# A change to a kernel

A Trainium2 kernel in raw Bass. Each change is traced through the code before it is run; then its result is given, and at the end why.

## The inputs

From the reference program:

~~~python
D_MODEL = 2048
BATCH = 1
SEQ = 256
DEPTH = 2
CTX_LEN = 256
GRID_W = 64
Q_BLOCK = 128
ROPE_THETA = 10000.0
EPS = 1e-6
GQA_HEADS = 8
GQA_KV_HEADS = 2
GQA_GROUP = GQA_HEADS // GQA_KV_HEADS
GQA_HEAD_DIM = 128
GQA_WIDTH = GQA_HEADS * GQA_HEAD_DIM
MLA_HEADS = 8
MLA_NOPE_DIM = 128
MLA_ROPE_DIM = 64
MLA_QK_DIM = MLA_NOPE_DIM + MLA_ROPE_DIM
MLA_V_DIM = 128
MLA_Q_RANK = 512
MLA_KV_RANK = 512
MLA_WIDTH = MLA_HEADS * MLA_V_DIM
D_MIX = GQA_WIDTH + MLA_WIDTH
IN_SIZES = (GQA_WIDTH, GQA_KV_HEADS * GQA_HEAD_DIM, GQA_KV_HEADS * GQA_HEAD_DIM, GQA_WIDTH,
            MLA_Q_RANK, MLA_KV_RANK, MLA_ROPE_DIM, MLA_WIDTH)
D_IN = GQA_WIDTH + 2 * GQA_KV_HEADS * GQA_HEAD_DIM + GQA_WIDTH + MLA_Q_RANK + MLA_KV_RANK + MLA_ROPE_DIM + MLA_WIDTH
D_POOL = D_MODEL // 2
D_ATTN = D_MODEL // 2
D_MIX_2 = D_POOL + D_ATTN
POOL_WINDOWS = (2, 4, 8, 16)
N_POOL_GROUPS = len(POOL_WINDOWS)
POOL_GROUP = D_POOL // N_POOL_GROUPS
DIFF_HEAD_DIM = 64
ROPE_BASE = 10000.0
def setup_inputs(seed=0):
    out = dict(first_inputs(seed))
    for name, value in second_inputs(seed + 1).items():
        if name != "x":
            out[name + "_2"] = value
    return out
def setup_inputs(seed=0):
    import zlib
    import numpy as np
    out = dict(_drawn_inputs(seed))
    spreads = {}
    factors = {'ctx': 3.554,
     'b_ada': 8.0,
     'norm_g': 8.0,
     'q_gain': 8.0,
     'k_gain': 8.0,
     'cq_gain': 8.0,
     'ckv_gain': 8.0,
     'w_uq': 3.374,
     'norm_w_2': 3.827,
     'pool_scale_2': 5.988,
     'q_norm_w_2': 8.0,
     'k_norm_w_2': 8.0,
     'lambda_q1_2': 3.451,
     'lambda_k1_2': 8.0,
     'lambda_k2_2': 7.483,
     'subln_w_2': 35.187}
    for name, (base, spread) in spreads.items():
        noise = np.random.default_rng([zlib.crc32(name.encode()), seed]).standard_normal(out[name].shape)
        drawn = base * np.exp(spread * noise) if base else spread * noise
        out[name] = __import__('jax').numpy.asarray(drawn.astype(out[name].dtype))
    for name, factor in factors.items():
        out[name] = (out[name] * factor).astype(out[name].dtype)
    return out
~~~

## The kernel

This version passes the check below. Parts that the changes do not touch are left out, as marked.

~~~python
from contextlib import ExitStack
import numpy as np
import concourse.bass as bass
from concourse import mybir
P = 128
D = 2048
KC = D // P
S = 256
T = 2 * S
HEADS = 8
HD = 128
KV_HEADS = 2
GQA_GROUP = HEADS // KV_HEADS
RANK = 512
RC = RANK // P
LAYERS = 4
EPS = 1e-6
GRID_W = 64
WINDOWS = (2, 4, 8, 16)
PAD = 8
# ... lines 21 to 23 left out
KS = 4
GF = 256
ADA_UNIT = 2048
ADA_ROWS = 3 * D // P
ADA_BLOCKS = 3 * D // 512
ADA_FIRST = 8
# ... lines 30 to 33 left out
ADA_ORDER = (0, 4, 1, 5, 2, 6, 3, 7, 8, 9, 10, 11)
# ... lines 35 to 42 left out
LAT = slice(S, T)
ALL = slice(0, T)
def lam_init(layer):
    return 0.8 - 0.6 * float(np.exp(-0.3 * layer))
def plan_phases():
    phases = []
    at = dict.fromkeys(("slot", "group", "fd", "fa", "tfull", "ada", "sq", "ms", "root", "apply", "head", "kroot",
                        "knorm", "att", "qk", "sub", "perm", "step", "xsq"), 0)
    def add(kind, **kw):
        ph = dict(kind=kind, at=dict(at), **kw)
        phases.append(ph)
        return ph
    def linear(name, layer, pairs, toks, mode, evac, dst, ada=0, sync=False, heads=None, att=None, sub=None,
# ... lines 56 to 59 left out
        at["group"] += 2 * pairs
        at["ada"] += ada
        at["sq"] += sum(1 for h in range(2 * pairs) if squares(name, h))
        if evac in ("copy", "res"):
            at["fd"] += 2 * pairs
        else:
# ... lines 66 to 73 stand in the diff
        steps = [(h, q0 + qt * P, nk) for h in range(HEADS)
                 for q0, nk in ([(S, T), (0, S)] if both else [(S, T)]) for qt in range(S // P)]
        a = dict(steps=steps, comps=comps, scale=scale, at0=at["att"], qk0=at["qk"], layer=layer, wide=wide)
        assert wide or len(steps) + 1 <= slots
# ... lines 78 to 105 stand in the diff
        if layer < 2:
            linear("q", layer, 2, toks, "feat", "copy", "Q", heads=q_heads, ahead=5, ada=2)
            linear("kv", layer, 1, ALL, "kv", "copy", "KV", ada=1, heads=all_stages({0: ("q", 3), 1: ("k", 0)}))
            att = attention(layer, 1, HD ** -0.5, 34, both)
            att["first"] = at["slot"]
            linear("cq", layer, 1, toks, "feat", "copy", "C", att=att, ada=1)
# ... lines 112 to 138 left out
        else:
# ... lines 140 to 146 left out
            linear("pool_v", layer, 2, toks, "feat", "copy", "Q", ada=ada, att=att)
            add("mix", layer=layer, att=att)
            at["slot"] += 2
            at["group"] += 4
            at["fd"] += 4
            linear("pool_g", layer, 2, toks, "feat", "gate", "Q", ada=ada, att=att)
# ... lines 153 to 166 stand in the diff
def squares(name, group):
    return name in ("q", "k") or (name == "kv" and group == 0)
def build(nc, dram, out):
# ... lines 170 to 172 left out
    with ctx:
        cursor = [(nc.sbuf_base + 31) // 32 * 32]
        def place(name, shape, dt=F32, at=None):
            words = int(np.prod(shape[1:]))
            if at is None:
                at = cursor[0]
                cursor[0] += (words * 4 + 31) // 32 * 32
                assert cursor[0] <= nc.sbuf_usable_end, (name, cursor[0])
            return nc.alloc_sbuf_tensor_at(name, shape, dt, offset=at)
        h_base = cursor[0]
        hh = place("h_high", [P, KC, T], F32R)
        hl = place("h_low", [P, KC, T], F32R)
# ... lines 185 to 189 left out
        xT = place("x_residual", [P, KC, T])
# ... lines 191 to 198 left out
        Q = place("mix_a", [P, HEADS, T])
        G = place("mix_b", [P, HEADS, T])
# ... lines 201 to 206 left out
        tmp = place("tmp", [P, 6, T])
# ... lines 208 to 210 left out
        adaT = place("ada", [P, LAYERS * ADA_ROWS, 4])
        adaB = place("ada_bias", [P, LAYERS * ADA_ROWS])
        mod_scale = place("mod_scale", [P, KC, 2])
        consts = place("consts", [P, 6, P])
        ONES, ONES64, IDENT = consts[:, 0, :], consts[:, 1, :], consts[:, 2, :]
# ... lines 216 to 218 left out
        ropeB = place("rope_mla", [P, 2, S])
        pool_v = place("pool_values", [P, 2, PAD + S + PAD])
        pool_s = place("pool_sums", [P, 2, PAD + S + PAD])
        pool_edge = place("pool_edge", [P, 4, 2, 2, PAD])
        cols = place("gain_cols", [P, N_COLS])
        sel = place("select", [P, 4])
# ... lines 225 to 230 stand in the diff
        M = ctx.enter_context(nc.psum_tensor("products", [P, 4, 512], F32))
        SC = ctx.enter_context(nc.psum_tensor("scores", [P, 2, 512], F32))
        B = ctx.enter_context(nc.psum_tensor("turned", [P, 512], F32))
        AD = ctx.enter_context(nc.psum_tensor("modulation", [P, 512], F32))
        def sem(name):
            return ctx.enter_context(nc.semaphore(name))
        raw_landed = [sem(f"raw_landed{i}") for i in range(RAW)]
        ada_landed = [sem(f"ada_landed{i}") for i in range(ADA_RING)]
        high_done, low_done = sem("high_done"), sem("low_done")
        slot_used = sem("slot_used")
        freed_act, freed_dve = sem("freed_act"), sem("freed_dve")
        squared = sem("squared")
        t_free = sem("t_free")
        ada_used, ada_rowed = sem("ada_used"), sem("ada_rowed")
        ada_col, ada_ready = sem("ada_col"), sem("ada_ready")
        sq_done, ms_done, root_done = sem("sq_done"), sem("ms_done"), sem("root_done")
# ... lines 247 to 252 stand in the diff
        turn_perm, turned = sem("turn_perm"), sem("turned")
        sc_done, max_done, exp_done, p_done = sem("sc_done"), sem("max_done"), sem("exp_done"), sem("p_done")
        tr_done, pt_done, o_done, o_read = sem("tr_done"), sem("pt_done"), sem("o_done"), sem("o_read")
        sub_sq, sub_sum, sub_root, sub_normed = sem("sub_sq"), sem("sub_sum"), sem("sub_root"), sem("sub_normed")
        y_high, y_low = sem("y_high"), sem("y_low")
        pooled, mix_done = sem("pooled"), sem("mix_done")
        cond_in = sem("cond_in")
        const_in, x_in, x_out, rope_in = sem("const_in"), sem("x_in"), sem("x_out"), sem("rope_in")
        cond_zero, cond_ready, lam_sum, lam_exp = sem("cond_zero"), sem("cond_ready"), sem("lam_sum"), sem("lam_exp")
        ends = {e: sem(f"phase_end_{e}") for e in ("pe", "act", "dve")}
        own_act, own_dve, own_pool = sem("own_act"), sem("own_dve"), sem("own_pool")
        block = ctx.enter_context(nc.Block())
        N_CONST = 16 * (len(SMALL) - 1)
        X_IN = {0: 32, 1: 64, 2: 96, 3: 112}
# ... lines 267 to 277 left out
        def columns_ready(layer, parts):
            return ADA_FIRST if layer == 0 and parts == 2 else \
                ADA_FIRST + ADA_SPANS.index((layer, parts - 1)) + 1
# ... lines 281 to 284 left out
        for ph in PH:
# ... lines 286 to 295 left out
        for ph in PH:
# ... lines 297 to 306 left out
        PARTS, n_parts = [], 0
        for ph in PH:
# ... lines 309 to 311 left out
            elif ph.get("ranks"):
                n_parts += RC
        def rank_places(ph):
            name = ph["ranks"]
            if name == "cq":
# ... lines 317 to 322 stand in the diff
            if u < OPEN_UNITS:
                place = ada_w[:, u % 4, :] if u % 4 < 2 else \
# ... lines 325 to 327 left out
        def split_beside(pi, t, split):
            beside = {5: {3: 1, 5: 2, 7: 3, 10: 4, 13: 5}, 3: {3: 1, 7: 2, 11: 3}}[PH[pi + 1]["ahead"]]
            if t in beside:
                split(PH[pi + 1]["at"]["slot"] + beside[t])
# ... lines 332 to 387 left out
            def step(ins):
                ins.then_inc(own_pool, 1)
                own_n[0] += 1
            def own():
                pool.wait_ge(own_pool, own_n[0])
# ... lines 393 to 402 left out
                    pool.wait_ge(freed_dve, 2 + ph["at"]["fd"] + n_tile // 2 + 1)
# ... lines 404 to 420 left out
                    pool.wait_ge(pooled, 8 * (ph["layer"] - 2) + n_tile + 1)
# ... lines 422 to 424 left out
        def _(act):
# ... lines 426 to 438 left out
            def mean_and_root(mean, root, src, inv):
                nc.scalar.activation(mean, src, ACT.Identity, scale=inv, bias=eps_col[:, 0:1])
                return nc.scalar.activation(root, src, ACT.Sqrt, scale=inv, bias=eps_col[:, 0:1])
# ... lines 442 to 449 left out
            def rank_side(ph, k):
# ... lines 451 to 455 left out
                if k == 0:
                    act.wait_ge(t_free, 1 + at["tfull"])
                    act.wait_ge(ada_col, ADA_FIRST + span_of(at["ada"])[0])
                    for t in range(RC):
                        if t >= 2:
                            act.wait_ge(ms_done, at["ms"] + t - 1)
                        nc.scalar.activation(tmp[:, sq + t % 2, 0:w], raw_c[:, t, :], ACT.Square).then_inc(sq_done, 1)
                if k == 1:
                    act.wait_ge(ms_done, at["ms"] + RC)
                    mean_and_root(tmp[:, mean, 0:w], tmp[:, root, 0:w], sums[:, 0:w], 1.0 / RANK).then_inc(root_done, 1)
                if k == 3:
                    for t in range(RC):
                        act.wait_ge(scaled, at["apply"] + t + 1)
                        nc.scalar.copy(high_c[:, t, :], raw_c[:, t, :]).then_inc(part_high, 1)
            def shift_chunk(layer, t, done):
                r, c = layer * ADA_ROWS + t, 2 * (layer // 2)
# ... lines 472 to 480 stand in the diff
                    row_copy(2 * c + 1, 8 * c + 8)
                    if c == 0:
                        act.wait_ge(x_in, 16)
                        act.wait_ge(ends["dve"], 1)
                        for t in range(KC):
# ... lines 486 to 493 stand in the diff
                        if k == 7:
                            evac(0, 0)
                        high(k)
                high(8)
                evac(0, 1)
# ... lines 499 to 559 left out
            for name in SMALL[1:]:
                dst = lamv if name == "lambdas" else places[name].ap()
                act.dma_start(dst, dram[name]).then_inc(const_in, 16)
            act.dma_start(xT[:, :, :], dram["x0"]).then_inc(x_in, 16)
            for pi, ph in enumerate(PH):
                at, kind = ph["at"], ph["kind"]
                handed_over(pi, act)
                if kind == "start":
# ... lines 568 to 570 left out
                    act.wait_ge(const_in, N_CONST)
                    act.wait_ge(lam_sum, 1)
# ... lines 573 to 596 stand in the diff
                    def evac(i, j):
                        half = (par0 + j) % 2
# ... lines 599 to 604 stand in the diff
                        act.wait_ge(t_free, at["tfull"] + 2 * i + j + 1)
                        nc.scalar.activation(tmp[:, 0:2, 0:n], M[:, 2 * half:2 * half + 2, 0:n],
# ... lines 607 to 638 left out
                elif kind == "ysplit":
# ... lines 640 to 642 left out
                    else:
                        act.wait_ge(x_out, 16 * layer)
                        act.dma_start(xT[:, :, LAT], dram["x_scratch"]).then_inc(x_in, 16)
                        if layer < 3:
                            act.dma_start(xT[:, :, 0:S], dram["ctx2"]).then_inc(x_in, 16)
                    for t in range(2 * HEADS):
                        src = (Q if t < HEADS else G)[:, t % HEADS, ph["toks"]]
                        nc.scalar.copy(hh[:, t, ph["toks"]], src).then_inc(y_high, 1)
                        split_beside(pi, t, high)
                    if layer == 1:
# ... lines 653 to 662 stand in the diff
                    nc.scalar.drain().then_inc(ends["act"], 1)
            act.wait_ge(x_out, 16 * LAYERS)
        @block.vector
        def _(dve):
            own_n = [0]
            def step(ins):
                ins.then_inc(own_dve, 1)
                own_n[0] += 1
            def own():
                dve.wait_ge(own_dve, own_n[0])
            def low(n):
# ... lines 674 to 701 left out
            def inverse_root(r, v, begun=False):
                if not begun:
                    inverse_begin(r, v)
                own()
                step(nc.vector.scalar_tensor_tensor(v, v, -0.5, r, ALU.mult, ALU.mult))
                own()
                return nc.vector.scalar_tensor_tensor(r, v, 1.5, r, ALU.add, ALU.mult)
            def rank_side(ph, k):
# ... lines 710 to 717 left out
                if k == 2:
                    own()
                    for t in range(RC):
                        c = COL[ph["ranks"]] + RC * ph["layer"] + t
                        x = raw_c[:, t, :]
                        nc.vector.scalar_tensor_tensor(x, x, cols[:, c:c + 1], tmp[:, root, 0:w],
                                                       ALU.mult, ALU.mult).then_inc(scaled, 1)
                if k == 3:
                    for t in range(RC):
                        dve.wait_ge(part_high, PARTS[PH.index(ph)] + t + 1)
                        nc.vector.tensor_tensor(low_c[:, t, :], raw_c[:, t, :], high_c[:, t, :].bitcast(F32),
                                                ALU.subtract).then_inc(part_low, 1)
            def scales(layer, t0, t1):
                r, c, g = layer * ADA_ROWS + KC, 2 * (layer // 2), COL["norm_g"] + KC * layer
                for st in range(2):
                    step(nc.vector.scalar_tensor_tensor(mod_scale[:, t0:t1, st], adaT[:, r + t0:r + t1, c + st], 1.0,
# ... lines 734 to 749 stand in the diff
                for c in range(4):
                    ada_columns(2 * c)
                    ada_columns(2 * c + 1)
# ... lines 753 to 760 stand in the diff
                    for t in range(4 * c, 4 * c + 4):
                        low_chunk(0, t, t + 1)
                    for k in OPEN_SLOTS[c]:
                        if k == 7:
                            evac(0, 0)
# ... lines 766 to 768 left out
            def head_side(ph, k):
# ... lines 770 to 779 left out
                if kind == "k" and s == 2:
# ... lines 781 to 783 left out
                    nc.vector.tensor_tensor(x, x, tmp[:, 0:2, :], ALU.mult).then_inc(k_normed, 1)
                if kind == "q" and j == 3 and s == 1:
# ... lines 786 to 788 left out
                    own()
                    scale = HD ** -0.5 if layer < 2 else 64 ** -0.5
                    nc.vector.tensor_scalar(v(q_rs), v(q_rs), scale, None, ALU.mult).then_inc(q_scaled, 1)
                if s == (3 if kind == "k" else 1):
                    dve.wait_ge(perm_done, e + 1)
                    x = buf[:, 2 * j:2 * j + 2, LAT]
                    if e > 0:
                        dve.wait_ge(roped, e)
                    rotate(x, B[:, :].rearrange("p (t n) -> p t n", t=2),
                           tmp[:, 4, :].rearrange("p (t n) -> p t n", t=2), ropeA, 2).then_inc(roped, 1)
            def rotate(x, other, scratch, table, tiles):
                cos = table[:, 0:1, :].to_broadcast([P, tiles, S])
                sin = table[:, 1:2, :].to_broadcast([P, tiles, S])
                step(nc.vector.tensor_tensor(scratch, other, sin, ALU.mult))
                step(nc.vector.tensor_tensor(x, x, cos, ALU.mult))
                own()
# ... lines 805 to 815 left out
                        last = nc.vector.tensor_scalar(stat[:, c % 8, 1:2], stat[:, c % 8, 0:1], -a["scale"], None,
                                                       ALU.mult)
# ... lines 818 to 868 left out
            for pi, ph in enumerate(PH):
                at, kind = ph["at"], ph["kind"]
                handed_over(pi, dve)
                if kind == "start":
# ... lines 873 to 883 left out
                    for l in range(2):
                        step(nc.vector.scalar_tensor_tensor(
                            lam[:, l:l + 1], lam[:, 4 + 2 * l + 1:6 + 2 * l], -lam_init(l),
                            lam[:, 4 + 2 * l:5 + 2 * l], ALU.add, ALU.subtract))
                        c = COL["subln"] + l
# ... lines 889 to 916 stand in the diff
                    layer = ph["layer"]
# ... lines 918 to 923 stand in the diff
                        g = i * 2 + j
                        complete = n0 + 8 * i + group_end(ph, i, j)
                        if ph["evac"] == "copy":
                            if squares(ph["name"], g):
                                dve.wait_ge(squared, at["sq"] + g + 1)
# ... lines 929 to 931 left out
                            if ph["mode"] == "tok" or (ph["mode"] == "kv" and j == 1):
                                v, gv = (v2, g) if ph["mode"] == "tok" else (vb, 0)
                                dst = v[:, :, :].rearrange("p t (g f) -> p t g f", f=GF)[:, :, gv, :]
                                ps = ps.rearrange("p b (h f) -> p (b h) f", f=GF)
                            else:
                                buf = {"Q": Q, "G": G, "KV": kb, "K2": k2, "C": craw}[ph["dst"]]
                                dst = buf[:, :, :].rearrange("p (g t) n -> p g t n", t=2)[:, 3 - g if ph["name"] == "pool_v" else g + ph["off"], :, toks]
# ... lines 939 to 944 left out
                            nc.vector.tensor_scalar(dst, ps, gain if gain is not None else 1.0, None,
                                                    ALU.mult).then_inc(freed_dve, 1)
                        elif ph["evac"] == "res":
                            dve.wait_ge(slot_used, complete)
                            xg = xT[:, :, :].rearrange("p (g t) n -> p g t n", t=2)
                            gate = adaT[:, :, :].rearrange("p (g t) c -> p g t c", t=2)
                            base = (layer * ADA_ROWS + 2 * KC) // 2
                            for t in range(2):
                                for st in ((0, 1) if n == T else (1,)):
                                    c = 2 * (layer // 2) + st
                                    x = xg[:, g, t, st * S:(st + 1) * S]
# ... lines 956 to 974 stand in the diff
                                dve.wait_ge(sub_normed, at["sub"] + 2 * g + 2)
                            dst = (Q if ph["dst"] == "Q" else G)[:, :, :].rearrange(
                                "p (g t) n -> p g t n", t=2)[:, g, :, toks]
                            tp = tmp[:, 0:2, 0:n]
                            if ph["evac"] == "silu":
                                nc.vector.tensor_scalar(dst, tp, 1.0, None, ALU.mult).then_inc(t_free, 1)
                            else:
                                nc.vector.tensor_tensor(dst, dst, tp, ALU.mult).then_inc(t_free, 1)
                    def round_(i):
# ... lines 984 to 994 left out
                            rank_side(ph, 8 * i + k)
                        if i < ph["ada"] and span_of(at["ada"] + i)[1] == 3:
# ... lines 997 to 1006 stand in the diff
                    for k, (name, g, mode) in enumerate(ph["evac"]):
                        low(at["slot"] + k + 1)
# ... lines 1009 to 1019 left out
                        if mode == "tok":
                            dst = vm[:, :, g * GF:(g + 1) * GF]
# ... lines 1022 to 1061 left out
                        nc.vector.tensor_tensor(hl[:, t, ph["toks"]], src, hh[:, t, ph["toks"]].bitcast(F32),
                                                ALU.subtract).then_inc(y_low, 1)
# ... lines 1064 to 1067 left out
        def _(pe):
# ... lines 1069 to 1085 left out
            def feature_chunk(n, half, kk, ks, rhs_h, rhs_l, w, first, last, tiles=2):
                wh = whi[:, n % SPL, :].rearrange("p (k f) -> p k f", k=ks)
                wl = wlo[:, n % SPL, :].rearrange("p (k f) -> p k f", k=ks)
                for t in range(tiles):
                    f = slice(t * P, (t + 1) * P)
                    ins = three(M[:, 2 * half + t, 0:w], [(wh[:, kk, f], rhs_h), (wh[:, kk, f], rhs_l),
                                                          (wl[:, kk, f], rhs_h)], first, last)
                return ins
            def token_chunk(n, half, kk, xh, xl, first, last):
                wh = whi[:, n % SPL, :].rearrange("p (k f) -> p k f", k=KS)
                wl = wlo[:, n % SPL, :].rearrange("p (k f) -> p k f", k=KS)
                for t in range(4):
                    tk = slice(t * P, (t + 1) * P)
                    o = M[:, 2 * half + t // 2, (t % 2) * GF:(t % 2 + 1) * GF]
# ... lines 1100 to 1105 stand in the diff
                pe.wait_ge(landed, 16 * count)
                if q == 0 and u > 0:
                    pe.wait_ge(ada_ready, u // 4)
                for j in range(4):
                    ins = nc.tensor.matmul(AD[32 * j:32 * j + 32, :], sc32[:, 4 * q + j, :],
                                           place[:, j * 512:(j + 1) * 512], start=q == 0, stop=q == 3)
                ins.then_inc(ada_used, 1)
            def ada_cols(b):
# ... lines 1114 to 1116 left out
                for m in range(4):
                    ins = nc.tensor.matmul(AD[:, 4 * m:4 * m + 4], ada_row[:, m * P:(m + 1) * P], sel[:, :],
# ... lines 1119 to 1223 left out
            def sub_side(ph, k):
# ... lines 1225 to 1228 left out
                nc.tensor.matmul(SC[:, 0, 0:w], ONES, tmp[:, 2, 0:w], start=True, stop=True).then_inc(sub_sum, 1)
            for pi, ph in enumerate(PH):
                at, kind = ph["at"], ph["kind"]
# ... lines 1232 to 1243 stand in the diff
                    OPENED = {0: (0, 1), 2: (2,), 4: (3,)}
                    def quarter(c):
                        for u in range(8 * c, 8 * c + 8):
                            ada_unit(u)
                            if u % 4 == 3:
                                ada_cols(u // 4)
# ... lines 1250 to 1257 stand in the diff
                            if opens(ph, i) and k in OPENED:
                                for c in OPENED[k]:
# ... lines 1260 to 1265 left out
                            for kk in range(KS):
                                c = KS * s + kk
                                first, last = c == 0, c == KC - 1
# ... lines 1269 to 1275 left out
                                else:
                                    ins = feature_chunk(n, half, kk, KS, hh[:, c, toks], hl[:, c, toks], w,
# ... lines 1278 to 1288 left out
                        if opens(ph, i):
                            for u in range(4 * ADA_FIRST, OPEN_UNITS):
# ... lines 1291 to 1298 stand in the diff
                    rh, rl = rank_places(PH[pi - 1])[2:4]
                    for k, (_, _, mode) in enumerate(ph["evac"]):
# ... lines 1301 to 1303 left out
                        for kk in range(KS):
                            if k == 0:
                                pe.wait_ge(part_low, PARTS[pi - 1] + kk + 1)
                            if mode == "tok":
                                ins = token_chunk(n, half, kk, rh[:, kk, :], rl[:, kk, :], kk == 0, kk == KS - 1)
                            else:
                                ins = feature_chunk(n, half, kk, KS, rh[:, kk, :], rl[:, kk, :], w,
# ... lines 1311 to 1375 left out
COL, N_COLS = {}, 0
for _name, _n in COL_SIZES.items():
    COL[_name] = N_COLS
# ... lines 1379 to 1389 left out
    col = np.tile(np.arange(GRID_W, dtype=f), S // GRID_W)
# ... lines 1391 to 1418 left out
    def groups(w, cols=None, wide=GF, paired=False):
# ... lines 1420 to 1425 left out
    for layer in range(2):
# ... lines 1427 to 1439 left out
    for layer in range(2):
# ... lines 1441 to 1456 left out
    first = ada[0].reshape(4, 4, P, ADA_BLOCKS, 512).transpose(3, 0, 2, 1, 4)[list(ADA_ORDER[:ADA_FIRST])]
# ... lines 1458 to 1462 left out
    cols = [columns(v) for v in (i["q_gain"], i["k_gain"], i["cq_gain"], i["ckv_gain"], i["norm_g"], i["norm_w_2"],
                                 i["final_g"], i["pool_scale_2"], two(i["q_norm_w_2"]), two(i["k_norm_w_2"]),
                                 i["subln_w_2"])]
# ... lines 1466 to 1473 left out
        cols=np.concatenate(cols, axis=1),
# ... lines 1475 to 1483 left out
    dram = {k: nc.dram_tensor(k, v.shape, F32, kind="ExternalInput").ap() for k, v in arrays.items()}
    dram["x_scratch"] = nc.dram_tensor("x_scratch", (P, KC, S), F32, kind="Internal").ap()
# ... lines 1486 to 1489 left out
~~~

## The check

Each version is built for the chip and then run in the instruction-level simulator with its race detector on. The run must end, and the outputs must be finite and agree with the reference within bounds. A version can fail by a data race, a semaphore race, a deadlock, NaN or inf, wrong values, a read of memory that it has not written, or a refusal by the build. The simulator fills memory that was never written with NaN and refuses most reads of bytes that still belong to an earlier tile. The race detector takes semaphore waits and drains, with what follows from them, as order. Queue order serves between TensorE's matmuls and transposes, except in the row-tile case below; on another engine it does not order a compute instruction's write after an earlier compute instruction's read, whatever the distance. It also counts as data races, when nothing orders them, two engines on one PSUM bank and 32-partition quadrant, reads included; two matmuls from different row tiles of one tiling mode into one bank and quadrant; and two Pool instructions in which different Q7 cores both read or both write the same 16 partitions, the cores being counted from each operand's start partition. A wait on an engine's compute instruction covers its earlier compute instructions. Most reads of SBUF or PSUM bytes last written under another tensor's name are refused, padding included.

## Change 1, to the kernel above

~~~diff
--- before.py
+++ after.py
@@ -66,8 +66,7 @@
             at["fa"] += 2 * pairs
             at["tfull"] += 2 * pairs
         if evac == "res":
-            at["xsq"] += 2 * pairs
-            at["ms"] += 1 if layer < LAYERS - 1 else 0
+            at["xsq"] += 2 * pairs - 1
         if sub:
             at["sub"] += HEADS
     def attention(layer, comps, scale, slots, both, wide=False):
@@ -78,28 +77,19 @@
         at["att"] += len(steps)
         at["qk"] += len(steps) * comps
         return a
-    def squares_sum(layer, toks):
-        add("ms", layer=layer, toks=toks)
-        at["ms"] += KC
-        at["step"] += KC
     def all_stages(groups):
         return {4 * g + s: (kind, j, s) for g, (kind, j) in groups.items() for s in range(4)}
-    def root(name, layer, toks):
-        add("root", name=name, layer=layer, toks=toks)
-        at["root"] += 1
     add("start")
     add("opening")
     at["ms"] += KC
     at["step"] += KC
-    at["root"] += 1
     at["apply"] += KC
     at["ada"] += ADA_FIRST
     for layer in range(LAYERS):
         both = layer % 2 == 0
         toks = ALL if both else LAT
-        if layer in (1, 3):
-            root("x", layer, ALL)
         if layer > 0:
+            add("root", layer=layer)
             add("apply", layer=layer, name="ada")
             at["apply"] += KC
         q_heads = {7: ("q", 0, 0), 8: ("q", 0, 1), 9: ("q", 1, 0), 10: ("q", 1, 1), 12: ("q", 2, 0), 13: ("q", 2, 1)}
@@ -153,14 +143,8 @@
             linear("attn_g", layer, 2, toks, "feat", "gate", "G", ada=ada, sync=True, sub=True)
         add("ysplit", layer=layer, toks=toks)
         linear("out", layer, 4, toks, "feat", "res", "X", ada=4 if layer < LAYERS - 1 else 0, ahead=3)
-        if layer == 1:
-            root("final", layer, LAT)
-            add("apply", layer=layer, name="final")
-            at["apply"] += KC
-        add("store", layer=layer)
-        if layer == 1:
-            squares_sum(2, LAT)
-            root("x", 2, ALL)
+        if layer != 1:
+            add("store", layer=layer)
     assert at["ada"] == ADA_QUADS, at["ada"]
     phases[-1]["end"] = dict(at)
     return phases
@@ -225,6 +209,8 @@
         lam = place("lambda", [P, 8])
         stat = place("softmax_stats", [P, 8, 4])
         eps_col = place("eps", [P, 1])
+        x_ms = place("x_mean_square", [P, 8])
+        x_rs = place("x_root", [P, 8])
         q_ms = place("q_mean_square", [P, 64])
         q_rs = place("q_root", [P, 64])
         lamv = tmp[:, 0, :].rearrange("p (a b d) -> p a b d", a=4, b=2)
@@ -247,6 +233,9 @@
         scaled = sem("scaled")
         part_high, part_low = sem("part_high"), sem("part_low")
         x_squared, x_summed = sem("x_squared"), sem("x_summed")
+        x_tile, x_tile_sq, x_gained, x_gain_sum = sem("x_tile"), sem("x_tile_sq"), sem("x_gained"), sem("x_gain_sum")
+        x_sums, x_var, x_rooted = sem("x_sums"), sem("x_var"), sem("x_rooted")
+        x_inverse, x_spread, x_ready, x_final = sem("x_inverse"), sem("x_spread"), sem("x_ready"), sem("x_final")
         sums_done, k_rooted, k_normed = sem("sums_done"), sem("k_rooted"), sem("k_normed")
         q_rooted, q_scaled = sem("q_rooted"), sem("q_scaled")
         perm_done, roped = sem("perm_done"), sem("roped")
@@ -317,6 +306,10 @@
                 toks = ph["toks"]
                 return toks, craw[:, 0:RC, toks], cqh[:, :, toks], c_low[:, 0:RC, toks], 2, 2, 3, SC[:, 0, :]
             return ALL, craw[:, RC:2 * RC, :], ckh[:, :, :], c_low[:, RC:2 * RC, :], 0, 4, 5, SC[:, 1, :]
+        XS = (0, 1, 3, 4)
+        def xs(t):
+            return tmp[:, XS[t % 4], :]
+        gained = pool_s[:, :, 0:S]
         def opens(ph, i):
             return ph["at"]["slot"] == 0 and i == 0
         def unit_place(u):
@@ -472,9 +465,16 @@
                 act.wait_ge(scaled, done)
                 for st in range(2):
                     tk = slice(st * S, (st + 1) * S)
-                    last = nc.scalar.activation(hh[:, t, tk], xT[:, t, tk], ACT.Identity,
+                    last = nc.scalar.activation(hh[:, t, tk], xs(t)[:, tk], ACT.Identity,
                                                 bias=adaT[:, r, c + st:c + st + 1])
                 last.then_inc(part_high, 1)
+            def x_root(layer):
+                n = 6 if layer == 2 else 4
+                nc.scalar.activation(stat[:, 7, 3:4], eps_col[:, 0:1], ACT.Sqrt)
+                act.wait_ge(x_var, layer + 1)
+                nc.scalar.activation(x_rs[:, 0:n], x_ms[:, 0:n], ACT.Sqrt).then_inc(x_rooted, 1)
+                act.wait_ge(x_spread, layer + 1)
+                nc.scalar.copy(tmp[:, 2, :], SC[:, 1, :]).then_inc(x_ready, 1)
             def opening(evac):
                 for c in range(4):
                     row_copy(2 * c, 8 * c + 4)
@@ -486,8 +486,7 @@
                             if t >= 2:
                                 act.wait_ge(ms_done, t - 1)
                             nc.scalar.activation(tmp[:, t % 2, :], xT[:, t, :], ACT.Square).then_inc(sq_done, 1)
-                        act.wait_ge(ms_done, KC)
-                        mean_and_root(tmp[:, 3, :], tmp[:, 2, :], SC[:, 0, :], 1.0 / D).then_inc(root_done, 1)
+                        x_root(0)
                     for t in range(4 * c, 4 * c + 4):
                         shift_chunk(0, t, t + 1)
                     for k in OPEN_SLOTS[c]:
@@ -573,24 +572,17 @@
                     nc.scalar.activation(lam[:, 4:8], lam[:, 0:4], ACT.Exp).then_inc(lam_exp, 1)
                     for c in range(2):
                         nc.scalar.copy(stat[:, 7, c:c + 1], cols[:, c:c + 1]).then_inc(freed_act, 1)
-                elif kind == "ms":
-                    act.wait_ge(x_in, X_IN[1])
-                    for t in range(KC):
-                        act.wait_ge(scaled, at["apply"] - KC + t + 1)
-                        if t >= 2:
-                            act.wait_ge(ms_done, at["ms"] + t - 1)
-                        nc.scalar.activation(tmp[:, t % 2, ph["toks"]], xT[:, t, ph["toks"]],
-                                             ACT.Square).then_inc(sq_done, 1)
                 elif kind == "root":
-                    act.wait_ge(ms_done, at["ms"])
-                    mean_and_root(tmp[:, 3, ph["toks"]], tmp[:, 2, ph["toks"]], SC[:, 0, ph["toks"]],
-                                  1.0 / D).then_inc(root_done, 1)
+                    x_root(ph["layer"])
                 elif kind == "apply" and ph["name"] == "ada":
                     layer = ph["layer"]
                     act.wait_ge(ada_ready, columns_ready(layer, 2))
                     for t in range(KC):
                         shift_chunk(layer, t, at["apply"] + t + 1)
                         split_beside(pi, t, high)
+                    if layer == 2:
+                        act.wait_ge(x_final, KC)
+                        act.dma_start(dram["x_scratch"], xT[:, :, LAT]).then_inc(x_out, 16)
                 elif kind == "linear":
                     n0, par0 = at["slot"], at["group"] % 2
                     n = ph["toks"].stop - ph["toks"].start
@@ -599,6 +591,27 @@
                         if squares(ph["name"], 2 * i + j):
                             nn = T if ph["name"] == "kv" else n
                             take_squares(n0 + 8 * i + group_end(ph, i, j), half, nn, at["sq"] + (2 * i + j))
+                        if ph["evac"] == "res" and ph["layer"] == 1:
+                            g = 2 * i + j
+                            if g > 0:
+                                act.wait_ge(x_gain_sum, g)
+                            for t in range(2):
+                                c = COL["final"] + 2 * g + t
+                                if g < 2 * ph["pairs"] - 1:
+                                    act.wait_ge(freed_dve, 2 + at["fd"] + g + 1)
+                                else:
+                                    act.wait_ge(x_tile, 2 * ph["layer"] + t + 1)
+                                    if t == 0:
+                                        nc.scalar.activation(tmp[:, 0, :], xT[:, 2 * g, :],
+                                                             ACT.Square).then_inc(x_tile_sq, 1)
+                                dst = gained[:, t, :] if g == 0 else tmp[:, 4, t * S:(t + 1) * S]
+                                nc.scalar.activation(dst, xT[:, 2 * g + t, LAT], ACT.Square,
+                                                     scale=cols[:, c:c + 1]).then_inc(x_gained, 1)
+                            return
+                        if ph["evac"] == "res" and ph["layer"] < LAYERS - 1 and 2 * i + j == 2 * ph["pairs"] - 1:
+                            act.wait_ge(x_tile, 2 * ph["layer"] + 1)
+                            nc.scalar.activation(tmp[:, 0, :], xT[:, 4 * i + 2, :], ACT.Square).then_inc(x_tile_sq, 1)
+                            return
                         if ph["evac"] not in ("silu", "gate"):
                             return
                         act.wait_ge(slot_used, n0 + 8 * i + 4 * (j + 1))
@@ -653,10 +666,7 @@
                         act.dma_start(ropeA[:, :, :], dram["rope_diff"]).then_inc(rope_in, 16)
                 elif kind == "store":
                     layer = ph["layer"]
-                    if layer == 1:
-                        act.wait_ge(scaled, at["apply"])
-                    else:
-                        act.wait_ge(freed_dve, 2 + at["fd"])
+                    act.wait_ge(freed_dve, 2 + at["fd"])
                     act.dma_start(out if layer == LAYERS - 1 else dram["x_scratch"],
                                   xT[:, :, LAT]).then_inc(x_out, 16)
                 if pi < len(PH) - 1:
@@ -734,16 +744,31 @@
                                                         cols[:, g + t0:g + t1], ALU.add, ALU.mult))
             def scale_chunk(t):
                 for st in range(2):
-                    x = xT[:, t, st * S:(st + 1) * S]
-                    last = nc.vector.scalar_tensor_tensor(x, x, mod_scale[:, t, st:st + 1],
-                                                          tmp[:, 2, st * S:(st + 1) * S], ALU.mult, ALU.mult)
+                    tk = slice(st * S, (st + 1) * S)
+                    last = nc.vector.scalar_tensor_tensor(xs(t)[:, tk], xT[:, t, tk], mod_scale[:, t, st:st + 1],
+                                                          tmp[:, 2, tk], ALU.mult, ALU.mult)
                 last.then_inc(scaled, 1)
+            def x_root(layer):
+                v, r = x_ms[:, 0:4], x_rs[:, 0:4]
+                dve.wait_ge(x_sums, layer + 1)
+                if layer != 2:
+                    nc.vector.tensor_scalar(v, SC[:, 0, 0:4], 1.0 / D, EPS, ALU.mult, ALU.add).then_inc(x_var, 1)
+                else:
+                    step(nc.vector.tensor_scalar(x_ms[:, 0:2], SC[:, 0, 0:2], 1.0 / D, EPS, ALU.mult, ALU.add))
+                    step(nc.vector.tensor_scalar(x_ms[:, 4:6], SC[:, 0, 2:4], 1.0 / D, EPS, ALU.mult, ALU.add))
+                    step(nc.vector.tensor_scalar(x_ms[:, 2:4], SC[:, 0, 4:6], 1.0 / D, None, ALU.mult))
+                    own()
+                    nc.vector.scalar_tensor_tensor(x_ms[:, 2:4], x_ms[:, 4:6], EPS, x_ms[:, 2:4], ALU.mult,
+                                                   ALU.add).then_inc(x_var, 1)
+                    v, r = x_ms[:, 0:6], x_rs[:, 0:6]
+                dve.wait_ge(x_rooted, layer + 1)
+                inverse_root(r, v).then_inc(x_inverse, 1)
             def low_chunk(layer, t, done):
                 r, c = layer * ADA_ROWS + t, 2 * (layer // 2)
                 dve.wait_ge(part_high, done)
                 for st in range(2):
                     tk = slice(st * S, (st + 1) * S)
-                    last = nc.vector.scalar_tensor_tensor(hl[:, t, tk], xT[:, t, tk], adaT[:, r, c + st:c + st + 1],
+                    last = nc.vector.scalar_tensor_tensor(hl[:, t, tk], xs(t)[:, tk], adaT[:, r, c + st:c + st + 1],
                                                           hh[:, t, tk].bitcast(F32), ALU.add, ALU.subtract)
                 last.then_inc(part_low, 1)
             def opening(evac):
@@ -753,8 +778,8 @@
                     dve.wait_ge(ada_ready, 2 * c + 2)
                     scales(0, 4 * c, 4 * c + 4)
                     if c == 0:
-                        dve.wait_ge(root_done, 1)
-                        step(inverse_root(tmp[:, 2, :], tmp[:, 3, :]))
+                        x_root(0)
+                        dve.wait_ge(x_ready, 1)
                     own()
                     for t in range(4 * c, 4 * c + 4):
                         scale_chunk(t)
@@ -889,28 +914,31 @@
                         step(nc.vector.tensor_scalar(cols[:, c:c + 1], cols[:, c:c + 1], 1.0 - lam_init(l), None,
                                                      ALU.mult))
                 elif kind == "root":
-                    dve.wait_ge(root_done, at["root"] + 1)
-                    step(inverse_root(tmp[:, 2, ph["toks"]], tmp[:, 3, ph["toks"]]))
+                    layer = ph["layer"]
+                    dve.wait_ge(ada_ready, columns_ready(layer, 2))
+                    scales(layer, 0, KC)
+                    if layer == 2:
+                        own()
+                        g = COL["final"]
+                        step(nc.vector.tensor_tensor(mod_scale[:, :, 1], mod_scale[:, :, 1], cols[:, g:g + KC],
+                                                     ALU.mult))
+                    x_root(layer)
                 elif kind == "apply":
                     layer = ph["layer"]
                     own()
-                    if ph["name"] == "final":
+                    dve.wait_ge(x_ready, layer + 1)
+                    for t in range(KC):
+                        scale_chunk(t)
+                        dve.wait_ge(scaled, at["apply"] + t + 1)
+                        if t >= 1:
+                            low_chunk(layer, t - 1, PARTS[pi] + t)
+                        split_beside(pi, t, low)
+                    low_chunk(layer, KC - 1, PARTS[pi] + KC)
+                    if layer == 2:
                         for t in range(KC):
                             x, c = xT[:, t, LAT], COL["final"] + t
-                            nc.vector.scalar_tensor_tensor(x, x, cols[:, c:c + 1], tmp[:, 2, LAT], ALU.mult,
-                                                           ALU.mult).then_inc(scaled, 1)
-                    else:
-                        dve.wait_ge(ada_ready, columns_ready(layer, 2))
-                        scales(layer, 0, KC)
-                        own()
-                        dve.wait_ge(x_out, 16 * layer)
-                        for t in range(KC):
-                            scale_chunk(t)
-                            dve.wait_ge(scaled, at["apply"] + t + 1)
-                            if t >= 1:
-                                low_chunk(layer, t - 1, PARTS[pi] + t)
-                            split_beside(pi, t, low)
-                        low_chunk(layer, KC - 1, PARTS[pi] + KC)
+                            nc.vector.scalar_tensor_tensor(x, x, cols[:, c:c + 1], SC[:, 0, LAT], ALU.mult,
+                                                           ALU.mult).then_inc(x_final, 1)
                 elif kind == "linear":
                     n0, par0, toks = at["slot"], at["group"] % 2, ph["toks"]
                     n = toks.stop - toks.start
@@ -918,6 +946,8 @@
                     if ph["evac"] == "res":
                         dve.wait_ge(x_in, X_IN[layer])
                         dve.wait_ge(ada_ready, columns_ready(layer, 3))
+                    if ph["name"] in ("kv", "k") and layer > 0:
+                        dve.wait_ge(x_out, 16 * layer)
                     def evac(i, j):
                         half = (par0 + j) % 2
                         ps = M[:, 2 * half:2 * half + 2, :]
@@ -956,19 +986,35 @@
                                     last = nc.vector.scalar_tensor_tensor(
                                         x, ps[:, t, (st * S if n == T else 0):(st * S if n == T else 0) + S],
                                         gate[:, g + base, t, c:c + 1], x, ALU.mult, ALU.add)
+                                if g == 2 * ph["pairs"] - 1 and layer < LAYERS - 1:
+                                    last = last.then_inc(x_tile, 1)
+                                    if t == 1:
+                                        dve.wait_ge(x_tile, 2 * layer + 2)
+                                        last = nc.vector.tensor_tensor(tmp[:, 1, :], xT[:, 2 * g + 1, :],
+                                                                       xT[:, 2 * g + 1, :], ALU.mult)
                             last.then_inc(freed_dve, 1)
-                            if layer < LAYERS - 1:
+                            if layer < LAYERS - 1 and g < 2 * ph["pairs"] - 1:
                                 dve.wait_ge(freed_dve, 2 + at["fd"] + g + 1)
-                                first = g == 0
-                                if not first and not (g == 1 and at["xsq"] == 0):
-                                    dve.wait_ge(x_summed, at["xsq"] + g - 1)
-                                sq = tmp[:, 2:4, :] if first else tmp[:, 0:2, :]
-                                nc.vector.tensor_tensor(sq, xg[:, g, :, :], xg[:, g, :, :],
-                                                        ALU.mult).then_inc(x_squared, 1)
-                                if not first:
-                                    dve.wait_ge(x_squared, at["xsq"] + g + 1)
+                                if g > 0 and at["xsq"] + g - 1 > 0:
+                                    dve.wait_ge(x_summed, at["xsq"] + g)
+                                sq = tmp[:, 2:4, :] if g == 0 else tmp[:, 0:2, :]
+                                done = nc.vector.tensor_tensor(sq, xg[:, g, :, :], xg[:, g, :, :], ALU.mult)
+                                if g == 0:
+                                    done.then_inc(x_summed, 1)
+                                else:
+                                    done.then_inc(x_squared, 1)
+                                    dve.wait_ge(x_squared, 6 * layer + g)
                                     nc.vector.tensor_tensor(tmp[:, 2:4, :], tmp[:, 2:4, :], sq,
                                                             ALU.add).then_inc(x_summed, 1)
+                            if layer == 1 and g < 2 * ph["pairs"] - 1:
+                                dve.wait_ge(x_gained, 2 * g + 2)
+                                if g == 0:
+                                    nc.vector.memset(stat[:, 6, 3:4], 0.0).then_inc(x_gain_sum, 1)
+                                else:
+                                    dve.wait_ge(x_gain_sum, g)
+                                    nc.vector.tensor_tensor(gained, gained,
+                                                            tmp[:, 4, :].rearrange("p (t n) -> p t n", t=2),
+                                                            ALU.add).then_inc(x_gain_sum, 1)
                         else:
                             dve.wait_ge(freed_act, 2 + at["fa"] + g + 1)
                             if ph["sub"]:
@@ -997,10 +1043,6 @@
                             span_columns(span_of(at["ada"] + i)[0])
                         evac(i, 1)
                     rounds(ph, round_)
-                    if ph["evac"] == "res" and layer < LAYERS - 1:
-                        dve.wait_ge(x_summed, at["xsq"] + 2 * ph["pairs"] - 1)
-                        nc.vector.tensor_tensor(tmp[:, 2, :], tmp[:, 2, :], tmp[:, 3, :],
-                                                ALU.add).then_inc(x_summed, 1)
                 elif kind == "short":
                     toks, layer = ph["toks"], ph["layer"]
                     n = toks.stop - toks.start
@@ -1100,6 +1142,22 @@
                     ins = three(o, [(xh[:, tk], wh[:, kk, :]), (xl[:, tk], wh[:, kk, :]), (xh[:, tk], wl[:, kk, :])],
                                 first and t % 2 == 0, last, skip=True)
                 return ins
+            def token_sums(a, col, first):
+                for tt in range(a.shape[-1] // P):
+                    ins = nc.tensor.matmul(SC[:, 0, col + tt:col + tt + 1], a[:, tt * P:(tt + 1) * P], ONES[:, 0:1],
+                                           start=first and tt == 0, stop=True, skip_group_check=True)
+                return ins
+            def x_broadcast(layer):
+                pe.wait_ge(x_inverse, layer + 1)
+                for tt in range(4):
+                    ins = nc.tensor.matmul(SC[:, 1, tt * P:(tt + 1) * P], x_rs[:, tt:tt + 1].to_broadcast([P, P]),
+                                           IDENT, start=True, stop=True)
+                if layer == 2:
+                    for tt in range(2):
+                        ins = nc.tensor.matmul(SC[:, 0, S + tt * P:S + (tt + 1) * P],
+                                               x_rs[:, 4 + tt:5 + tt].to_broadcast([P, P]), IDENT,
+                                               start=True, stop=True)
+                ins.then_inc(x_spread, 1)
             def ada_unit(u):
                 q = u % 4
                 place, landed, count = unit_place(u)
@@ -1232,12 +1290,6 @@
                 handed_over(pi, pe)
                 if kind == "start":
                     pe.wait_ge(cond_ready, 1)
-                elif kind == "ms":
-                    pe.wait_ge(root_done, at["root"])
-                    for t in range(KC):
-                        pe.wait_ge(sq_done, at["step"] + t + 1)
-                        nc.tensor.matmul(SC[:, 0, ph["toks"]], ONES, tmp[:, t % 2, ph["toks"]], start=t == 0,
-                                         stop=t == KC - 1).then_inc(ms_done, 1)
                 elif kind == "linear":
                     n0, g0, u0, toks = at["slot"], at["group"], 4 * at["ada"], ph["toks"]
                     w = toks.stop - toks.start
@@ -1250,8 +1302,10 @@
                         if c == 0:
                             for t in range(KC):
                                 pe.wait_ge(sq_done, t + 1)
-                                nc.tensor.matmul(SC[:, 0, :], ONES, tmp[:, t % 2, :], start=t == 0,
-                                                 stop=t == KC - 1).then_inc(ms_done, 1)
+                                last = token_sums(tmp[:, t % 2, :], 0, t == 0).then_inc(ms_done, 1)
+                            pe.wait_ge(ms_done, KC)
+                            nc.tensor.drain().then_inc(x_sums, 1)
+                            x_broadcast(0)
                     def round_(i):
                         beside = i < ph["ada"] and not opens(ph, i)
                         for k, (j, s) in enumerate(slot_plan(ph, i)):
@@ -1291,8 +1345,24 @@
                                 span_unit(u)
                     rounds(ph, round_)
                     if ph["evac"] == "res" and ph["layer"] < LAYERS - 1:
-                        pe.wait_ge(x_summed, at["xsq"] + 2 * ph["pairs"])
-                        nc.tensor.matmul(SC[:, 0, :], ONES, tmp[:, 2, :], start=True, stop=True).then_inc(ms_done, 1)
+                        layer, g = ph["layer"], 2 * ph["pairs"] - 1
+                        pe.wait_ge(x_summed, at["xsq"] + g)
+                        token_sums(tmp[:, 2, :], 0, True)
+                        token_sums(tmp[:, 3, :], 0, False)
+                        if layer == 1:
+                            pe.wait_ge(x_gain_sum, g)
+                            for t in range(2):
+                                token_sums(gained[:, t, :], 4, False)
+                        pe.wait_ge(x_tile_sq, layer + 1)
+                        token_sums(tmp[:, 0, :], 0, False)
+                        if layer == 1:
+                            pe.wait_ge(x_gained, 2 * g + 2)
+                            for t in range(2):
+                                token_sums(tmp[:, 4, t * S:(t + 1) * S], 4, False)
+                        pe.wait_ge(freed_dve, 2 + at["fd"] + g + 1)
+                        token_sums(tmp[:, 1, :], 0, False).then_inc(x_sums, 1)
+                elif kind == "root":
+                    x_broadcast(ph["layer"])
                 elif kind == "short":
                     toks = ph["toks"]
                     w = toks.stop - toks.start
~~~

### Trace

1. Hunks in order.
 - Planning: `xsq` grows by 7 per "out". The `ms`, `root` and "final" phases go, one "root" stands before each "apply" for layers 1 to 3, and layer 1's store goes.
 - `x_ms`, `x_rs` ([P, 8]) and eleven semaphores are new.
 - `XS = (0, 1, 3, 4)` names tmp planes; `gained` is `pool_s[:, :, 0:S]`.
 - ACT: `shift_chunk` reads `xs(t)`; `x_root` is new; layer 2's apply issues the DMA to x_scratch; "out" gets squares.
 - DVE: `scale_chunk` writes `xs(t)` instead of xT; new `x_root`; final gain in layer 2; the x_out wait moves to "kv"/"k"; the "res" sums are rewritten.
 - PE: `token_sums` into `SC[:, 0]`, `x_broadcast` into `SC[:, 1]` and, in layer 2, the upper half of `SC[:, 0]`.

2. Counts of removed work. Opening keeps `ms` and `step` at KC: sixteen `token_sums(...).then_inc(ms_done, 1)`. The single ms_done of each "out" and the 16 of `squares_sum` go with their plan entries. root_done loses both its opening increment and `at["root"] += 1`. `scaled` loses the final apply's 16 along with that apply's `at["apply"] += KC`. These agree.

3. x_out. Layer 0 store gives 16, layer 2's apply DMA 32, layer 2's store 48, layer 3's store 64. Layer 1 ysplit waits 16, layer 2 waits 32, layer 3 waits 48, the end waits 64. Does the new kv wait block? For layer 2, ACT issues the DMA after `act.wait_ge(x_final, KC)`, and DVE's x_final loop follows its low chunks, whose part_high increments ACT made earlier. No cycle.

4. `token_sums` in the opening. The stationary operand is 128 token columns, the moving one `ONES[:, 0:1]`, the output one fp32 column. t=0, tt=0 has start=True; tt=1..3 have start=False. Would those add to stale data? The Trainium skill's PSUM page says the first clears the bits of the whole 2 KiB bank on the quadrants written, so the other columns overwrite and t=1..15 accumulate. Then `pe.wait_ge(ms_done, KC)` and a drain carry x_sums. In "out", only `token_sums(tmp[:, 2, :], 0, True)` starts, and columns 4 and 5 are first written with clear bits. Correct.

5. The opening's root handshake. DVE reaches `x_root(0)` after `ada_ready` 2, which needs units 0 to 7, issued by PE before the sums. DVE: x_sums 1, write x_ms, x_var 1. ACT: sqrt into x_rs, x_rooted 1. DVE: inverse, x_inverse 1. PE: broadcast, x_spread 1. ACT: copy to tmp 2, x_ready 1. Each waiter has already made the increment the next one needs. `x_rs[:, tt:tt+1].to_broadcast([P, P])` against IDENT gives out[m, n] = x_rs[n], the token's root on every partition. ACT's copy starts after PE's last write, so no bank collision. The preload into `stat[:, 7, 3:4]` reads eps_col after `ends["dve"]`.

6. xs ring. scale_chunk(t) overwrites plane t%4, last used by t-4. In "apply" at t=4, DVE has waited scaled for chunk 3 after issuing low_chunk(2), so its own read low_chunk(0) is covered; low_chunk(2) waited ACT's part_high for chunk 2, covering ACT's read of chunk 0. At t=15 it is the same with 11. In the opening, four chunks are scaled, then lowered. Chunk 4 comes after `scales` steps and `own()`, which cover the low chunks, and low_chunk waited ACT. Tmp 0 and 1 held squares until x_sums. Plane 2 is outside XS. Group evacuations that use tmp come after the group's slots, hence after all of part_low. Closed.

7. "res" sums, layer 0. g=0: square to tmp 2:4, x_summed 1. g=1: square to tmp 0:2, x_squared 1; `x_squared >= 6*0+1` covers the earlier square; add, x_summed 2. g=2 waits x_summed 2. g=6 ends with x_summed 7, x_squared 6. g=7: x_tile 1 after tile 14, x_tile 2 after tile 15. ACT squares tile 14 into tmp 0 after x_tile 1, covering g=6's add; DVE waits x_tile 2 before writing tmp 1, then freed_dve. Layer 1 starts with xsq=7, and its g=1 waits 8: consistent. PE waits x_summed xsq+7, x_tile_sq layer+1 and the eighth freed_dve before reading each plane.

8. Layer 1's gained sum. ACT g=0 writes `gained` with x_gained 2; DVE answers with the memset, x_gain_sum 1. ACT g=1 writes tmp 4, x_gained 4; DVE adds, x_gain_sum 2. g=6: 14 and 7. ACT g=7 waits 7 before reusing tmp 4; the last x_gained is 16, which PE awaits as 2*7+2. Does ACT block on freed_dve while DVE blocks on ACT? DVE increments freed_dve before it waits x_gained. The position of ACT's `evac` against its row copies is left out, so a cycle with `span_columns` cannot be excluded there.

9. pool_s pads. `gained` covers columns 0..255 of 272, including eight left pad columns. If the mix of layers 2 and 3 relied on pads of pool_s zeroed once, values would be wrong. Those lines are left out; the name is sums, which Pool writes itself. Open, not shown to fail.

10. Layer 2 algebra. Columns 0:2 are context, 2:4 latent squares, 4:6 gained squares. V = SC[2:4]/D + EPS goes to x_ms[4:6], and x_ms[2:4] = V*EPS + G. The norm of x·g·rsqrt(V) is x·g/sqrt(G + EPS·V), so it matches, with g folded into `mod_scale[:, :, 1]`. `own()` stands before the dependent operation, and x_var is on the last. x_rs[4:6] = rsqrt(V) is spread to SC[:, 0, 256:512], which is LAT, and x_final multiplies there.

11. Lifetimes after that. DVE reads SC[:, 0] until x_final 16; ACT waits it before the next phase, so ACT's later squares, and PE sums awaiting them, come after. DVE writes xT in x_final after waiting scaled for chunk 15, so scale_chunk's reads are finished. The DVE operation takes one PSUM input. x_rs is rewritten by ACT only after earlier x_spread waits.

12. Reloads still work. ysplit reloads xT from x0 or x_scratch. ACT has waited scaled, and low chunks no longer read xT. Layer 1's ctx2 half is squared by DVE after `x_in` 64, and ACT reads it after x_tile, which follows that wait.

13. The riskiest new access is the xs ring in tmp; it closes on `dve.wait_ge(scaled, at["apply"] + t + 1)` with `dve.wait_ge(part_high, done)`. The remaining doubts are the unseen ACT round order and pool_s pads. No printed line fails, so the forecast is a pass.

Verdict before the run: it passes the check (chance of passing: 73 in 100).

### Result

The version failed with a data race.

~~~text
RaceCondition: Single-core race (core 0)
READ(rope_heads_78) without proper synchronization with prior op WRITE(rope_heads_78) that updates rope_in to 16, but this READ only waited on rope_in >= 0. The prior op is SDMA packets on HWDGE queue of Activation (qActDynamicHW) engines 0,1,2,3,4,5,6,7,8,9,10,11,12,13,14,15 (#14 on engine 0).
Prior Instruction I-3410 : ACT DMACopy out=[dt.float32@rope_heads_78_set:[[512, 128], [1, 512]]] in=[dt.float32@rope_diff_set:[[512, 128], [1, 512]]] queue=qActDynamicHW mode=Copy oob_is_err=True cce_op=AluOpType.bypass single_packet=False ant_dge_precooked=True  update:S[rope_in]+=16
Current Instruction I-7718 : DVE TensorTensor wait:S[roped]>=10 out=[dt.float32@tmp_71_set+2048:[[3072, 128], [1, 512]]] in=[dt.float32@turned_set:[[512, 128], [1, 512]], dt.float32@rope_heads_78_set+256:[[512, 128], [0, 2], [1, 256]]] op=AluOpType.mult  update:S[own_dve]++1
~~~

## Trying a fix

The message says that DVE's read of `rope_heads` (`ropeA`) in `rotate` has no order after ACT's DMA from `rope_diff`, which brings `rope_in` to 16. The read waits `roped` >= 10. Layers 0 and 1 rotate five times each (four q groups, one k), so it is layer 2's first rotation. ACT issues the load in layer 1's `ysplit`. Before the change, layer 1's later store on the same queue raised `x_out` to 32, and layer 2's apply waited `x_out` >= 16 * 2 before any rotation. That wait covered the earlier load. The change drops that store and moves the wait to `kv`/`k`, likely after the first q rotation. A repair can give DVE the load's own completion. Layer 2's root phase precedes every layer 2 rotation, and one wait there serves layer 3 too.

~~~diff
--- before.py
+++ after.py
@@ -920,4 +920,5 @@
                     if layer == 2:
                         own()
+                        dve.wait_ge(rope_in, 16)
                         g = COL["final"]
                         step(nc.vector.tensor_tensor(mod_scale[:, :, 1], mod_scale[:, :, 1], cols[:, g:g + KC],
~~~

`rope_in` >= 16 on DVE in layer 2's root phase orders every later rotation after the table load. ACT issued that load in layer 1's `ysplit`, before `out`, so the wait cannot close a cycle, and the message gives 16 as the full count. No space or other count changes. What may still show is a fault hidden later in layers 2 and 3: the borrowed `pool_s` pads, the delayed `x_out` wait, or wrong values. A pass is more likely than not. Chance of passing: 77 in 100.

The patched version passed the check.

The run confirms that DVE's missing wait on `rope_in` was the reported fault and that no other fault stops the check; the patched version was not run on a chip. The patch cures it and keeps the whole change. It stands earlier than the read needs, so layer 2's `x_root` and apply on DVE no longer overlap an unfinished load. Beside `dve.wait_ge(roped, e)` it would serve too, in layers 2 and 3 only. The place of the first q rotation before `k` rests on left-out lines.

## Why change 1 failed

By the Trainium skill's DMA page, a semaphore increment lands only after earlier writes of its SDMA engine. The load and layer 1's store shared 16 engines, so the store's full count implied a landed table, which most likely was all that protected `rotate`.

On a chip a stale table would give wrong rotations, since the page's guarantee is the full increment. Layer 1's whole "out" phase lies between, so whether the load would ever be late is unclear (not run).

The trace in hindsight. Step 3 met the moved wait and asked only "Does the new kv wait block?". It checked counts and cycles. It never asked what else DVE had learned from x_out reaching 32 in "apply".

Step 12 then went through the ysplit reloads and passed over `act.dma_start(ropeA[:, :, :], dram["rope_diff"]).then_inc(rope_in, 16)` in the same phase. Following that buffer to its reader, `rotate(..., ropeA, 2)`, shows a printed gap: the waits beside it are on perm_done and roped only. The x_in loads that layer 1's "out" waits for are issued ahead of the rope load, so they do not cover it either.

Step 6 also has an order wrong: DVE waits `scaled` for chunk 3 before it issues `low_chunk(2)`, not after. That wait still covers `low_chunk(0)`, so its conclusion stands.

Step 13 closes with "No printed line fails". That is false: the printed move of the `x_out` wait leaves the printed `ropeA` read without a wait that implies `rope_in` 16. The two doubts that the step keeps, the ACT round order and the pads, are not the fault that was reported.

To carry over. When a change removes a DMA or moves a wait on its semaphore, list the earlier DMAs whose landing that wait also covered, among them those on the same queue whose SDMA engines all take part in the awaited DMA after them, and check that each later access that relied on them still waits on something that implies it.
